# A change to a kernel

A Trainium2 kernel in raw Bass. Each change is traced through the code before it is run; then its result is given, and at the end why.

## The inputs

From the reference program:

~~~python
D_MODEL = 1024
BATCH = 1
SEQ = 256
DEPTH = 1
D_MIX = D_MODEL
ATTN_HEADS = 8
HEAD_DIM = 64
D_ATTN = ATTN_HEADS * HEAD_DIM
CONV_GROUPS = 8
D_CONV = D_MIX - D_ATTN
CONV_WIDTH = 3
IDX_HEADS = 8
IDX_DIM = 64
MAX_TOPK = 256
Q_BLOCK = 128
PEER_HEADS = 8
PEER_KEYS = 128
PEER_EXPERTS = PEER_KEYS * PEER_KEYS
PEER_HALF = 128
PEER_QDIM = 2 * PEER_HALF
PEER_TOPK = 16
EPS = 1e-6
SPLITS = [D_ATTN, D_ATTN, D_ATTN, D_CONV, D_CONV, D_CONV, IDX_HEADS * IDX_DIM, IDX_DIM, IDX_HEADS]
D_IN = sum(SPLITS)
DEPTH_2 = 2
N_Q_HEADS = 8
N_KV_HEADS = 2
ATTN_WIDTH = N_Q_HEADS * HEAD_DIM
KV_WIDTH = N_KV_HEADS * HEAD_DIM
WINDOW = 128
ATTN_BLOCK = 128
GMLP_GROUPS = 4
GMLP_GROUP_DIM = 128
GMLP_WIDTH = GMLP_GROUPS * GMLP_GROUP_DIM
CHUNK = 128
SPLITS_2 = (ATTN_WIDTH, KV_WIDTH, KV_WIDTH, ATTN_WIDTH,
          GMLP_WIDTH, GMLP_WIDTH, GMLP_WIDTH, D_MODEL, D_MODEL)
IN_WIDTH = sum(SPLITS_2)
ALPHA = (2 * DEPTH_2) ** 0.25
BETA = (8 * DEPTH_2) ** -0.25
LN_EPS = 1e-5
def setup_inputs(seed=0):
    out = dict(first_inputs(seed))
    for name, value in second_inputs(seed + 1).items():
        if name != "x":
            out[name + "_2"] = value
    return out
def setup_inputs(seed=0):
    import zlib
    import numpy as np
    out = dict(_drawn_inputs(seed))
    spreads = {}
    factors = {'norm2_w': 3.552,
     'q_norm_w': 8.0,
     'k_norm_w': 8.0,
     'conv_b': 8.0,
     'attn_out_norm_w': 4.049,
     'conv_out_norm_w': 4.512,
     'b_in_2': 8.0,
     'attn_sinks_2': 58.396,
     'gmlp_ln_g_2': 64.0,
     'gmlp_ln_b_2': 64.0,
     'b_spatial_2': 29.177,
     'b_out_2': 3.041}
    for name, (base, spread) in spreads.items():
        noise = np.random.default_rng([zlib.crc32(name.encode()), seed]).standard_normal(out[name].shape)
        drawn = base * np.exp(spread * noise) if base else spread * noise
        out[name] = __import__('jax').numpy.asarray(drawn.astype(out[name].dtype))
    for name, factor in factors.items():
        out[name] = (out[name] * factor).astype(out[name].dtype)
    return out
~~~

## The kernel

This version passes the check below. Parts that the changes do not touch are left out, as marked.

~~~python
from contextlib import ExitStack
import concourse.bass as bass
from concourse import mybir
ALU = mybir.AluOpType
ACT = mybir.ActivationFunctionType
AX = mybir.AxisListType.X
F32 = mybir.dt.float32
I32 = mybir.dt.int32
U32 = mybir.dt.uint32
P = 128
T = 256
NT = T // P
D = 1024
KC = D // P
HEADS, DH = 8, 64
HC = HEADS * DH // P
# ... lines 17 to 19 left out
EXPERT_HEADS, KEYS, PICKS = 8, 128, 16
LAYERS = 2
ALPHA = (2 * LAYERS) ** 0.25
# ... lines 23 to 40 stand in the diff
def head1(h):
    return 2 * (h % 4) + h // 4
class Chain:
    def __init__(self, eng, sem, spare=None):
        self.eng, self.sem, self.base, self.n, self.spare = eng, sem, 0, 0, spare
    def mark(self, ins):
        self.n += 1
        ins.then_inc(self.sem, 1)
    def wait(self):
        self.eng.wait_ge(self.sem, self.base + self.n)
# ... lines 51 to 61 left out
def build(nc, a, out):
    ctx = ExitStack()
    with ctx:
        def sb(name, shape, dt=F32):
# ... lines 66 to 79 stand in the diff
        mod = sb("mod", [P, 48])
        gain = sb("gain", [P, KC])
        eps = sb("eps", [P, 2])
        ident = sb("ident", [P, P])
        ones = sb("ones", [P, P])
# ... lines 85 to 99 left out
            def take(self, n):
                self.at += n
                assert self.at <= self.ap.shape[1]
                return self.ap[:, self.at - n:self.at]
# ... lines 104 to 109 left out
        cc = r1.take(HC * T).rearrange("p (c t) -> p c t", t=T)
        ytok = r1.take(NT * 512).rearrange("p (n f) -> p n f", n=NT)
        w1 = Area(work[:, :])
        iqT = w1.take(HC * T).rearrange("p (c t) -> p c t", t=T)
        ikT = w1.take(T)
        iw = w1.take(NT * HEADS).rearrange("p (n h) -> p n h", n=NT)
# ... lines 116 to 120 left out
        keep = [w1.take(P), w1.take(T)]
        u = w1.take(HC * (T + 2)).rearrange("p (c t) -> p c t", t=T + 2)
        cb = w1.take(HC * T).rearrange("p (c t) -> p c t", t=T)
# ... lines 124 to 130 stand in the diff
        s_cur = w3.take(2 * KEYS).rearrange("p (s k) -> p s k", s=2)
        s_left = w3.take(2 * KEYS).rearrange("p (s k) -> p s k", s=2)
# ... lines 133 to 152 left out
        r4 = Area(flat)
        qT = r4.take(HC * T).rearrange("p (c t) -> p c t", t=T)
# ... lines 155 to 167 stand in the diff
        xb = w4.take(KC * T).rearrange("p (c t) -> p c t", t=T)
        res = w4.take(KC * T).rearrange("p (c t) -> p c t", t=T)
        bias8 = w4.take(HEADS * T).rearrange("p (h k) -> p h k", k=T)
        sq2 = w4.take(KC * T).rearrange("p (c t) -> p c t", t=T)
        pj = ctx.enter_context(nc.psum_tensor("pj", [P, 2, 512], F32))
        aux = ctx.enter_context(nc.psum_tensor("aux", [P, 6, 512], F32))
        h2_tok = [pj[:, :, :].rearrange("p b n -> p (b n)"), aux[:, 0:2, :].rearrange("p b n -> p (b n)")]
        x_loaded, c_loaded, cols_loaded, par_loaded = sem("x_loaded"), sem("c_loaded"), sem("cols_loaded"), sem("par_loaded")
        w_loaded = [sem(f"w_loaded{s}") for s in range(RING)]
        ada_loaded = [sem(f"ada_loaded{s}") for s in range(ADA_RING)]
        ada_used = sem("ada_used")
        pool_chain, dve_chain, act_chain = sem("pool_chain"), sem("dve_chain"), sem("act_chain")
        pool_spare, dve_spare = sem("pool_spare"), sem("dve_spare")
# ... lines 181 to 184 left out
        std_ready = sem("std_ready")
        h_ready = sem("h_ready")
        h_scaled = sem("h_scaled")
        proj = sem("proj")
        taken_act, taken_dve = sem("taken_act"), sem("taken_dve")
        idx_raw, idx_relu, idx_score, idx_causal, keep_ready = (
            sem("idx_raw"), sem("idx_relu"), sem("idx_score"), sem("idx_causal"), sem("keep_ready"))
        qk_sq, qk_sum, qk_std, qk_ready = sem("qk_sq"), sem("qk_sum"), sem("qk_std"), sem("qk_ready")
        u_ready, conv_y, conv_sq, conv_sum, conv_std, conv_done = (
            sem("u_ready"), sem("conv_y"), sem("conv_sq"), sem("conv_sum"), sem("conv_std"), sem("conv_done"))
        def at(l, per, k):
            return k if l is None else l * per + k
        names = ("logits", "negmax", "probs", "p_turned", "p_out", "summed", "y_ready",
# ... lines 198 to 204 stand in the diff
        u_loaded = [sem(f"u_loaded{s}") for s in range(ROWS)]
        v_loaded = [sem(f"v_loaded{s}") for s in range(ROWS)]
        u_used, v_used = sem("u_used"), sem("v_used")
        peer_out, peer_turned, x_ready = sem("peer_out"), sem("peer_turned"), sem("x_ready")
        bias_iota, bias_lin, bias_ready = sem("bias_iota"), sem("bias_lin"), sem("bias_ready")
        vn_ready, vn_std, vn_stat = sem("vn_ready"), sem("vn_std"), sem("vn_stat")
        mixed, yg_ready, gated = sem("mixed"), sem("yg_ready"), sem("gated")
        xb_ready = sem("xb_ready")
# ... lines 213 to 226 stand in the diff
        def bank_free(pe, m, l=None):
            if l is None:
                if m >= 2:
                    own = OWN_1[m - 2]
                    pe.wait_ge({"a": taken_act, "d": taken_dve}[own], OWN_1[:m - 1].count(own))
            elif m >= 2:
                own = OWN_2[m - 2]
                n = OWN_2[:m - 1].count(own)
                if own == "a":
                    pe.wait_ge(taken_act, l * A2 + A1 + n)
                else:
                    pe.wait_ge(taken_dve, l * D2 + D1 + n)
        def w_wait(eng, n, l=None):
            if l is None:
# ... lines 241 to 247 stand in the diff
            return qn[64 * (h // 4):64 * (h // 4) + 64, h % 4, t * P:(t + 1) * P]
        def k1(h, s):
# ... lines 250 to 259 left out
        def logit_bank(t, h):
            return aux[:, h // 4, (h % 4) * P:(h % 4 + 1) * P] if t == 0 else \
                aux[:, 2 + h // 2, (h % 2) * T:(h % 2 + 1) * T]
        block = ctx.enter_context(nc.Block())
# ... lines 264 to 307 stand in the diff
        @block.gpsimd
        def _(pool):
# ... lines 310 to 313 left out
            pool.memset(ones[:, :], 1.0).then_inc(const_ready, 1)
            pool.memset(zeros[:, 0:1], 0.0).then_inc(u_used, ROWS)
            pool.memset(zeros[:, 1:], 0.0).then_inc(v_used, ROWS)
            def load_ada(n):
                if n >= ADA_RING:
                    pool.wait_ge(ada_used, n - ADA_RING + 1)
                pool.dma_start(ada[:, n % ADA_RING, :], a["w_ada"][n]) \
                    .then_inc(ada_loaded[n % ADA_RING], 16)
            for n in range(ADA_RING):
                load_ada(n)
            pool.memset(mean[:, :], 1.0 / D).then_inc(const_ready, 1)
# ... lines 325 to 329 left out
                               pattern=[[0, DH]], channel_multiplier=-1).then_inc(const_ready, 1)
            pool.affine_select(out=blk[:, DH:], in_=blk[:, DH:], compare_op=ALU.is_ge, fill=0.0, base=-DH,
# ... lines 332 to 346 stand in the diff
                pool.tensor_tensor(u[:, c, 2:], u[:, c, 2:], cc[:, c, :], ALU.mult).then_inc(u_ready, 1)
            for c in range(HC):
                y, tmp = cc[:, c, :], sq[:, 4 + c, :]
# ... lines 350 to 357 left out
                pool.wait_ge(taken_act, base + 8 + c + 1)
                pool.tensor_tensor(y, y, cb[:, c, :], ALU.mult).then_inc(conv_y, 1)
# ... lines 360 to 378 left out
            pool.affine_select(out=bias8[:, :, :], in_=bias8[:, :, :], compare_op=ALU.is_ge, fill=MASKED,
                               base=-1, pattern=[[0, HEADS], [1, T]], channel_multiplier=-1).then_inc(bias_ready, 1)
# ... lines 381 to 388 left out
        def _(act):
            chain = Chain(act, act_chain)
            act.dma_start(cbc, a["c"].partition_broadcast(P).rearrange("p o d -> p (o d)")).then_inc(c_loaded, 16)
            act.dma_start(cols[:, :], a["cols"]).then_inc(cols_loaded, 16)
# ... lines 393 to 399 stand in the diff
            act.wait_ge(c_loaded, 16)
            nc.scalar.activation(cbc, cbc, ACT.Silu).then_inc(c_silu, 1)
            act.wait_ge(x_loaded, 16)
            for c in range(KC):
                nc.scalar.activation(sq[:, c, :], xT[:, c, :], ACT.Square).then_inc(squares, 1)
            act.wait_ge(const_ready, 2)
            act.wait_ge(sums, 1)
            nc.scalar.activation(rstd[:, :], aux[:, 0, 0:T], ACT.Sqrt, bias=eps[:, 0:1], scale=1.0 / D).then_inc(std_ready, 1)
            for c in range(KC):
                act.wait_ge(h_scaled, c + 1)
                nc.scalar.activation(hT[:, c, :], hT[:, c, :], ACT.Identity, bias=mod[:, c:c + 1]).then_inc(h_ready, 1)
            taken = [0]
            def take(dst, func=ACT.Copy, l=None, cols_=slice(0, T), sq_to=None, **kw):
                m = taken[0]
                taken[0] += 1
                if l is None:
                    act.wait_ge(proj, m + 1)
                else:
                    act.wait_ge(proj, l * M2 + (M1 + m + 1))
                if sq_to is not None:
                    nc.scalar.activation(sq_to, pj[:, m % 2, cols_], ACT.Square).then_inc(qk_sq, 1)
                nc.scalar.activation(dst, pj[:, m % 2, cols_], func, **kw).then_inc(taken_act, 1)
# ... lines 422 to 473 left out
            for c in range(HC):
                act.wait_ge(conv_y, c + 1)
                nc.scalar.activation(sq[:, c, :], cc[:, c, :], ACT.Square).then_inc(conv_sq, 1)
            act.wait_ge(conv_sum, 1)
            nc.scalar.activation(rstd[:, :], aux[:, 4, 0:T], ACT.Sqrt, bias=eps[:, 0:1], scale=1.0 / 512).then_inc(conv_std, 1)
            taken[0] += 8
            for c in range(KC):
                act.wait_ge(taken_dve, c + 1)
                nc.scalar.activation(sq[:, c, :], xT[:, c, :], ACT.Square).then_inc(squares, 1)
            act.wait_ge(sums, 2)
            nc.scalar.activation(rstd[:, :], aux[:, 5, 0:T], ACT.Sqrt, bias=eps[:, 0:1], scale=1.0 / D).then_inc(std_ready, 1)
# ... lines 485 to 509 stand in the diff
                taken[0] = 0
                def col(n):
                    return lcol[:, bass.ds(l, 1), n:n + 1].rearrange("p o n -> p (o n)")
# ... lines 513 to 541 left out
                nc.scalar.activation(rstd[:, :], aux[:, 1, 0:T], ACT.Sqrt, bias=eps[:, 1:2]).then_inc(ln_std, 1)
                for c in range(KC):
                    act.wait_ge(ln_scaled, l * KC + (c + 1))
                    nc.scalar.activation(xT[:, c, :], res[:, c, :], ACT.Identity, bias=col(LNB + c)).then_inc(x_ready, 1)
        @block.tensor
        def _(pe):
# ... lines 548 to 577 stand in the diff
            for k in range(KC):
                ins = mm(pj[:, m % 2, 0:T], w[:, k, 0:P], hT[:, k, :], start=(k == 0), stop=(k == KC - 1))
            ins.then_inc(proj, 1)
# ... lines 581 to 585 left out
            ins.then_inc(proj, 1)
            pe.wait_ge(taken_act, 5)
            for t in range(NT):
                for h in range(HEADS):
                    r = slice(64 * (h // 4), 64 * (h // 4) + 64)
# ... lines 591 to 598 stand in the diff
                for b in range(2):
# ... lines 600 to 615 stand in the diff
                        ins = mm(logit_bank(t, h), q(h, t), k(h, (t + 1) * P), start=True, stop=True)
                        if h % (4 >> t) == (4 >> t) - 1:
                            ins.then_inc(s["logits"], 1)
            def turn_p(s, buf, l=None):
                for t in range(NT):
                    pe.wait_ge(s["probs"], at(l, NT * HEADS, (t + 1) * HEADS))
# ... lines 622 to 627 left out
            def sum_v(s, buf, v, l=None):
                for t in range(NT):
                    pe.wait_ge(s["p_out"], at(l, 6, 2 if t == 0 else 6))
# ... lines 631 to 634 left out
            def turn_y(s, y, l=None):
                for t in range(NT):
                    pe.wait_ge(s["y_ready"], at(l, NT, t + 1))
                    for c in range(HC):
                        ins = nc.tensor.transpose(aux[:, 2 + t, c * P:(c + 1) * P], y[:, t, c * P:(c + 1) * P], ident[:, :])
                    ins.then_inc(s["y_turned"], 1)
            pe.wait_ge(qk_ready, 2)
# ... lines 642 to 650 stand in the diff
            for c in range(HC):
                ins = mm(aux[:, 4, 0:T], ones[:, :], sq[:, c, :], start=(c == 0), stop=(c == HC - 1))
# ... lines 653 to 683 stand in the diff
                       start=True, stop=False, skip_group_check=True)
                with pe.Fori(0, EXPERT_HEADS // 2) as i:
# ... lines 686 to 700 left out
                    ins.then_inc(peer_turned, 1)
            with pe.Fori(0, LAYERS) as l:
# ... lines 703 to 741 stand in the diff
                    for g in range(4):
                        o = aux[:, 4 + t, g * P:(g + 1) * P]
# ... lines 744 to 760 stand in the diff
                ins.then_inc(means, 1)
# ... lines 762 to 766 left out
        def _(dve):
# ... lines 768 to 770 left out
            def ada_tiles(lo, hi):
                for n in range(lo, hi):
                    dve.wait_ge(ada_loaded[n % ADA_RING], 16 * (n // ADA_RING + 1))
                    tile = ada[:, n % ADA_RING, :]
                    v.tensor_tensor_reduce(tile, tile, cbc, 1.0, 0.0, ALU.mult, ALU.add, mod[:, n:n + 1]).then_inc(ada_used, 1)
                dve.wait_ge(ada_used, hi)
                chain.link(v.tensor_tensor(mod[:, lo:hi], mod[:, lo:hi], cols[:, B_ADA + lo:B_ADA + hi], ALU.add))
            def part(n):
                return mod[:, n * KC:(n + 1) * KC]
            def norm(n, weight, scale):
# ... lines 781 to 784 left out
                for c in range(KC):
                    v.scalar_tensor_tensor(hT[:, c, :], xT[:, c, :], gain[:, c:c + 1], rstd[:, :], ALU.mult, ALU.mult).then_inc(h_scaled, 1)
            dve.wait_ge(c_silu, 1)
            dve.wait_ge(cols_loaded, 32)
# ... lines 789 to 795 stand in the diff
                    dve.wait_ge(idx_relu, 2 * t + h // (4 >> t) + 1)
                    w, r = iw[:, t, head1(h):head1(h) + 1], probs(relu, t, h)
# ... lines 798 to 802 left out
            for t in range(NT):
                dve.wait_ge(idx_causal, t + 1)
                for n in range(TOPK // 8):
                    src = score[t] if n == 0 else left[t]
                    chain.link(v.max(top8[:, :], src))
# ... lines 808 to 819 stand in the diff
                    if l is not None:
# ... lines 821 to 828 left out
            def over_sums(s, y, t, l=None):
                chain.link(v.reciprocal(ssum[:, t, :], ssum[:, t, :]))
                dve.wait_ge(s["summed"], at(l, NT, t + 1))
# ... lines 832 to 834 left out
            for t in range(NT):
                dve.wait_ge(att1["probs"], (t + 1) * HEADS)
# ... lines 837 to 839 left out
            for t in range(NT):
# ... lines 841 to 846 stand in the diff
                v.scalar_tensor_tensor(cc[:, c, :], cc[:, c, :], cols[:, CNV_W + c:CNV_W + c + 1], rstd[:, :], ALU.mult, ALU.mult) \
                    .then_inc(conv_done, 1)
            for c in range(KC):
                m = M1 - 2 * EXPERT_HEADS - KC + c
                dve.wait_ge(proj, m + 1)
                v.scalar_tensor_tensor(xT[:, c, :], pj[:, m % 2, 0:T], mod[:, 2 * KC + c:2 * KC + c + 1], xT[:, c, :], ALU.mult, ALU.add) \
# ... lines 853 to 859 stand in the diff
                for half in range(2):
                    hs = slice(8 * half, 8 * half + 8)
# ... lines 862 to 867 left out
            def route(par, i, g):
                dve.wait_ge(s_taken, 2 * i + (g + 1))
# ... lines 870 to 920 left out
            with dve.Fori(0, LAYERS) as l:
# ... lines 922 to 971 left out
                for c in range(KC):
                    m = A2 + 2 * KC + c
                    dve.wait_ge(xb_ready, l * KC + (c + 1))
                    dve.wait_ge(proj, l * M2 + (M1 + m + 1))
                    v.scalar_tensor_tensor(res[:, c, :], pj[:, m % 2, 0:T], col(BOUT + c), xb[:, c, :], ALU.add, ALU.add).then_inc(taken_dve, 1)
                dve.wait_ge(means, l + 1)
                for c in range(KC):
                    v.tensor_tensor(res[:, c, :], res[:, c, :], aux[:, 0, 0:T], ALU.subtract).then_inc(centred, 1)
# ... lines 980 to 984 left out
def kernel(**inputs):
    import numpy as np
# ... lines 987 to 995 stand in the diff
    part = {n: w_in[:, 512 * i:512 * i + 512] for i, n in enumerate(["q", "k", "v", "cb", "cc", "cx", "iq"])}
    ik, iw = w_in[:, 3584:3648], w_in[:, 3648:3656]
    w2, b2 = x["w_in_2"], x["b_in_2"]
    order = np.concatenate([np.arange(64) + 64 * h for c in range(4) for h in (c, c + 4)])
    order1 = np.concatenate([np.arange(DH) + DH * head1(h) for h in range(HEADS)])
    at2 = dict(k=512, v=640, za=768, ug=1280, vg=1792, zg=2304, ga=2816, gg=3840, end=4864)
    def cut(z, n, width):
        return z[..., at2[n]:at2[n] + width]
    arrays = {
# ... lines 1005 to 1026 stand in the diff
        "sink": x["attn_sinks_2"].reshape(1, -1),
        "lcol": np.stack([np.concatenate([col(z) for z in (b2[l][order], b2[l][512:640], cut(b2[l], "ug", 512), cut(b2[l], "zg", 512),
# ... lines 1029 to 1039 left out
    done = run_bass_kernel_spmd(nc, [{"in_" + n: z for n, z in arrays.items()}], core_ids=[0])
    return done.results[0]["out_T"].reshape(D, T).T.reshape(1, T, D)
~~~

## The check

Each version is built for the chip and then run in the instruction-level simulator with its race detector on. The run must end, and the outputs must be finite and agree with the reference within bounds. A version can fail by a data race, a semaphore race, a deadlock, NaN or inf, wrong values, a read of memory that it has not written, or a refusal by the build. The simulator fills memory that was never written with NaN and refuses most reads of bytes that still belong to an earlier tile. The race detector takes semaphore waits and drains, with what follows from them, as order. Queue order serves between TensorE's matmuls and transposes, except in the row-tile case below; on another engine it does not order a compute instruction's write after an earlier compute instruction's read, whatever the distance. It also counts as data races, when nothing orders them, two engines on one PSUM bank and 32-partition quadrant, reads included; two matmuls from different row tiles of one tiling mode into one bank and quadrant; and two Pool instructions in which different Q7 cores both read or both write the same 16 partitions, the cores being counted from each operand's start partition. A wait on an engine's compute instruction covers its earlier compute instructions. Most reads of SBUF or PSUM bytes last written under another tensor's name are refused, padding included.

## Change 1, to the kernel above

~~~diff
--- before.py
+++ after.py
@@ -23,18 +23,32 @@
 RMS_EPS, LN_EPS = 1e-6, 1e-5
 LOW = -3.0e38
 MASKED = -1.0e30
-RING = 4
-WTILE = KC * 512
+RING = 8
+WUNIT = KC * 256
 ADA_RING = 5
 ADA_TILES = 6 * D // P
 ROWS = 8
 N1W, N2W, B_ADA, CONV_W, CONV_B, ATT_W, CNV_W, Q_W, K_W, COLS = 0, 8, 16, 64, 76, 80, 84, 88, 89, 90
 BQ, BK, BUG, BZG, BZA, BGA, BGG, BOUT, LNG, LNB, LCOLS = 0, 4, 5, 9, 13, 17, 25, 33, 41, 49, 57
 RV, RVG, RSP, LROWS = 0, 128, 640, 1152
-TILES_1 = ["iq", "idx", "q", "k", "v", "cc", "cx", "cb", "out0", "out1", "wq0", "wq1", "wq2", "wq3", "sub"]
-TILES_2 = ["q", "kv", "vg", "ug", "zg", "za", "ga0", "ga1", "gg0", "gg1",
-           "ba0", "ba1", "bg0", "bg1", "out0", "out1"]
-N1, N2 = len(TILES_1), len(TILES_2)
+def halves(name, n=512, chunks=KC, width=256):
+    return [(name, at, min(width, n - at), chunks) for at in range(0, n, width)]
+UNITS_1 = halves("iq") + [("idx", 0, 136, KC)]
+for name in ("q", "k", "v", "cc", "cx", "cb"):
+    UNITS_1 += halves(name)
+UNITS_1 += halves("out", D)
+MIX_UNITS = len(UNITS_1)
+for h in range(0, EXPERT_HEADS, 2):
+    UNITS_1 += [("sub", h * 2 * KEYS, 4 * KEYS, 1), ("wq", h * 256, 256, KC), ("wq", h * 256 + 256, 256, KC)]
+UNITS_2 = halves("q") + [("k", 0, P, KC), ("v", 0, P, KC)] + halves("vg") + halves("ug") + halves("zg") + halves("za") + \
+    halves("ga", D) + halves("gg", D) + halves("ba", D, HC) + halves("bg", D, HC) + halves("out", D)
+N1, N2 = len(UNITS_1), len(UNITS_2)
+def starts(units):
+    at = [0]
+    for _, _, width, chunks in units:
+        at.append(at[-1] + width * chunks)
+    return at
+AT_1, AT_2 = starts(UNITS_1), starts(UNITS_2)
 ROUTE_STEPS = 24
 LAYER_STEPS = 32
 assert N2 % RING == 0
@@ -66,14 +80,14 @@
             return ctx.enter_context(nc.sbuf_tensor(name, shape, dt))
         def sem(name):
             return ctx.enter_context(nc.semaphore(name))
-        wring = sb("wring", [P, RING, WTILE])
+        wring = sb("wring", [P, RING, WUNIT])
         rows = sb("rows", [P, 2 * ROWS, D])
         xT = sb("xT", [P, KC, T])
         hT = sb("hT", [P, KC, T])
         work = sb("work", [P, 8192])
         wsT = sb("wsT", [P, LAYERS * 4, P])
         lnv = sb("lnv", [P, LAYERS, 2, 512])
-        brow = sb("brow", [1, LAYERS, LROWS])
+        pq = sb("pq", [P, 2, 2, T])
         sink = sb("sink", [P, LAYERS, HEADS])
         cols = sb("cols", [P, COLS])
         lcol = sb("lcol", [P, LAYERS, LCOLS])
@@ -124,7 +138,7 @@
         yaT = iqT
         relu = p_buf
         w2 = Area(work[:, :])
-        pqT = w2.take(2 * EXPERT_HEADS * T).rearrange("p (c t) -> p c t", t=T)
+        w2.take(4096)
         s_all = w2.take(NT * EXPERT_HEADS * 2 * KEYS).rearrange("p (g k) -> p g k", k=2 * KEYS)
         w3 = Area(work[:, :])
         diag = w3.take(PICKS * P).rearrange("p (j q) -> p j q", q=P)
@@ -155,13 +169,15 @@
         kT = r4.take(T)
         v2 = r4.take(NT * P).rearrange("p (n f) -> p n f", n=NT)
         vg = r4.take(NT * 512).rearrange("p (n f) -> p n f", n=NT)
-        p2_buf = [r4.take(HEADS * P), r4.take(HEADS * T)]
+        p2 = r4.take(HEADS * (P + T))
+        p2_buf = [p2[:, 0:HEADS * P], p2[:, HEADS * P:]]
         pt2_buf = [r4.take(HEADS * P), r4.take(HEADS * T)]
         za = r4.take(HC * T).rearrange("p (c t) -> p c t", t=T)
         ug = r4.take(HC * T).rearrange("p (c t) -> p c t", t=T)
         zg = r4.take(HC * T).rearrange("p (c t) -> p c t", t=T)
         ytok2 = r4.take(NT * 512).rearrange("p (n f) -> p n f", n=NT)
-        sgg = r4.take(KC * T).rearrange("p (c t) -> p c t", t=T)
+        sgg = p2[:, 0:KC * T].rearrange("p (c t) -> p c t", t=T)
+        brow = r4.take(LAYERS * LROWS)[0:1].rearrange("o (l n) -> o l n", l=LAYERS)
         ya2T = qT
         sga = hT
         w4 = Area(work[:, :])
@@ -198,7 +214,9 @@
                  "y_sq", "y_std", "y_turned", "y_done", "sink_in", "sink_exp")
         att1 = {s: sem(f"att1_{s}") for s in names}
         att2 = {s: sem(f"att2_{s}") for s in names}
+        queries, queries_out = sem("queries"), sem("queries_out")
         expert_scores, scores_out = sem("expert_scores"), sem("scores_out")
+        brow_loaded = sem("brow_loaded")
         h2_turned = sem("h2_turned")
         s_taken, routed, gate_exp, dots_act, diag_ready = (
             sem("s_taken"), sem("routed"), sem("gate_exp"), sem("dots_act"), sem("diag_ready"))
@@ -213,14 +231,21 @@
         means, centred, centred_sq, variances, ln_std, ln_scaled = (
             sem("means"), sem("centred"), sem("centred_sq"), sem("variances"), sem("ln_std"), sem("ln_scaled"))
         stored = sem("stored")
-        OWN_1 = ["a"] * (4 + 2 + 4 + 4 + NT + 4 + 4 + 4) + ["d"] * 8 + ["a"] * 16
+        OWN_1 = ["a"] * (4 + 2 + 4 + 4 + NT + 4 + 4 + 4) + ["d"] * 8
         OWN_2 = ["a"] * (4 + 1 + 1 + NT + 4 + 4 + 4 + 8 + 8) + ["d"] * 24
         M1, M2 = len(OWN_1), len(OWN_2)
         assert M1 % 2 == 0 and M2 % 2 == 0
-        PER_1 = {"idx": 2, "v": NT, "sub": 0}
-        PER_2 = {"kv": 2, "vg": NT}
-        DONE_1 = [sum(PER_1.get(x, 4) for x in TILES_1[:n + 1]) for n in range(N1)]
-        DONE_2 = [sum(PER_2.get(x, 4) for x in TILES_2[:n + 1]) for n in range(N2)]
+        def done(units, token_major):
+            n, out = 0, []
+            for name, at, width, _ in units:
+                if name in token_major:
+                    n += NT if at else 0
+                else:
+                    n += {"idx": 2, "v": 1}.get(name, width // P)
+                out.append(n)
+            return out
+        DONE_1 = done(UNITS_1[:MIX_UNITS], ("v",))
+        DONE_2 = done(UNITS_2, ("vg",))
         assert DONE_1[-1] == M1 and DONE_2[-1] == M2
         A1, D1 = OWN_1.count("a"), OWN_1.count("d")
         A2, D2 = OWN_2.count("a"), OWN_2.count("d")
@@ -241,7 +266,8 @@
                 eng.wait_ge(w_loaded[n % RING], 16 * (n // RING + 1))
             else:
                 eng.wait_ge(w_loaded[(N1 + n) % RING], l * (16 * N2 // RING) + 16 * ((N1 + n) // RING + 1))
-        def w_slot(n, width, l=None, chunks=KC):
+        def w_slot(n, l=None):
+            _, _, width, chunks = (UNITS_1 if l is None else UNITS_2)[n]
             s = n % RING if l is None else (N1 + n) % RING
             return wring[:, s, 0:chunks * width].rearrange("p (k n) -> p k n", n=width)
         def q1(h, t):
@@ -264,44 +290,29 @@
         @block.sync
         def _(sp):
             sp.dma_start(xT[:, :, :], a["xT"].rearrange("c p t -> p c t")).then_inc(x_loaded, 16)
-            width = {"idx": KC * 136, "sub": 2 * EXPERT_HEADS * KEYS}
-            order = {n: i for i, n in enumerate(["iq", "q", "k", "v", "cc", "cx", "cb"])}
-            for n, name in enumerate(TILES_1):
+            for n, (name, at, width, chunks) in enumerate(UNITS_1):
+                if n == 0:
+                    sp.wait_ge(ada_used, 8)
                 if n >= RING:
-                    sp.wait_ge(proj, DONE_1[n - RING])
-                if n == 2:
-                    sp.wait_ge(ada_used, 10)
-                if name in order:
-                    src = a["w_in"][order[name]]
-                elif name == "idx":
-                    src = a["w_idx"]
-                elif name.startswith("out"):
-                    src = a["w_out"][int(name[3:])]
-                elif name.startswith("wq"):
-                    src = a["wq"][int(name[2:])]
-                else:
-                    src = a["subkeys"]
-                sp.dma_start(wring[:, n % RING, 0:width.get(name, WTILE)], src).then_inc(w_loaded[n % RING], 16)
-            main = ["q", "vg", "ug", "zg", "za", "ga0", "ga1", "gg0", "gg1"]
+                    was = n - RING
+                    if was < MIX_UNITS:
+                        sp.wait_ge(proj, DONE_1[was])
+                    elif UNITS_1[was][0] == "wq":
+                        sp.wait_ge(queries, UNITS_1[was][1] // P + 2)
+                    else:
+                        sp.wait_ge(expert_scores, UNITS_1[was][1] // (2 * KEYS) + 2)
+                sp.dma_start(wring[:, n % RING, 0:width * chunks], a["w1"][:, AT_1[n]:AT_1[n + 1]]).then_inc(w_loaded[n % RING], 16)
+            sp.wait_ge(queries, 2 * EXPERT_HEADS)
+            sp.wait_ge(expert_scores, EXPERT_HEADS)
             with sp.Fori(0, LAYERS) as l:
-                for j, name in enumerate(TILES_2):
-                    slot = (N1 + j) % RING
-                    if j >= RING:
-                        sp.wait_ge(proj, l * M2 + (M1 + DONE_2[j - RING]))
-                    elif j < RING - 1:
-                        sp.wait_ge(proj, l * M2 + DONE_1[N1 - RING + j])
+                for n, (name, at, width, chunks) in enumerate(UNITS_2):
+                    slot = (N1 + n) % RING
+                    if n >= RING:
+                        sp.wait_ge(proj, l * M2 + (M1 + DONE_2[n - RING]))
                     else:
-                        sp.wait_ge(proj, l * M2 + M1)
-                        sp.wait_ge(expert_scores, NT * 4)
-                    if name in main:
-                        src, n = a["w_in2"][bass.ds(l, 1), main.index(name)], WTILE
-                    elif name == "kv":
-                        src, n = a["w_kv2"][bass.ds(l, 1), 0], KC * 256
-                    elif name[0] == "b":
-                        src, n = a["w_br2"][bass.ds(l, 1), 2 * (name[1] == "g") + int(name[2])], WTILE // 2
-                    else:
-                        src, n = a["w_out2"][bass.ds(l, 1), int(name[3:])], WTILE
-                    sp.dma_start(wring[:, slot, 0:n], src.rearrange("o p n -> (o p) n")).then_inc(w_loaded[slot], 16)
+                        sp.wait_ge(proj, l * M2 + (M1 + DONE_2[n - RING + N2] - M2))
+                    sp.dma_start(wring[:, slot, 0:width * chunks],
+                                 a["w2"][bass.ds(l, 1), :, AT_2[n]:AT_2[n + 1]].rearrange("o p n -> (o p) n")).then_inc(w_loaded[slot], 16)
             sp.wait_ge(x_ready, KC * (1 + LAYERS))
             sp.dma_start(out.rearrange("c p t -> p c t"), xT[:, :, :]).then_inc(stored, 16)
             sp.wait_ge(stored, 16)
@@ -332,15 +343,17 @@
                                pattern=[[0, DH]], channel_multiplier=1).then_inc(const_ready, 1)
             pool.iota(count16[:, :], pattern=[[1, PICKS]], base=0, channel_multiplier=0).then_inc(const_ready, 1)
             pool.memset(u[:, :, 0:2], 0.0).then_inc(const_ready, 1)
-            pool.wait_ge(par_loaded, 64)
+            pool.wait_ge(par_loaded, 48)
             pool.affine_select(out=wsT[:, :, :], in_=wsT[:, :, :], compare_op=ALU.is_ge, fill=0.0, base=0,
                                pattern=[[0, LAYERS * 4], [1, P]], channel_multiplier=-1).then_inc(const_ready, 1)
-            for n in range(ADA_RING, 5 * KC + ADA_RING):
+            for n in range(ADA_RING, 3 * KC + ADA_RING):
                 load_ada(n)
             for t in range(NT):
                 pool.wait_ge(idx_score, t + 1)
                 pool.affine_select(out=score[t], in_=score[t], compare_op=ALU.is_ge, fill=LOW, base=t * P,
                                    pattern=[[-1, (t + 1) * P]], channel_multiplier=1).then_inc(idx_causal, 1)
+            for n in range(3 * KC + ADA_RING, 5 * KC + ADA_RING):
+                load_ada(n)
             base = 4 + 2 + 4 + 4 + NT
             for c in range(HC):
                 pool.wait_ge(taken_act, base + 4 + c + 1)
@@ -393,7 +406,6 @@
             act.dma_start(wsT[:, :, :], a["wsT"].rearrange("g s t -> s g t")).then_inc(par_loaded, 16)
             act.dma_start(lnv[:, :, :, :].rearrange("p l k f -> p (l k f)"),
                           a["lnv"].partition_broadcast(P).rearrange("p o d -> p (o d)")).then_inc(par_loaded, 16)
-            act.dma_start(brow[:, :, :].rearrange("o l n -> o (l n)"), a["brow"]).then_inc(par_loaded, 16)
             act.dma_start(sink[:, :, :].rearrange("p l h -> p (l h)"),
                           a["sink"].partition_broadcast(P).rearrange("p o d -> p (o d)")).then_inc(par_loaded, 16)
             act.dma_start(lcol[:, :, :], a["lcol"]).then_inc(cols_loaded, 16)
@@ -485,25 +497,41 @@
             for c in range(KC):
                 act.wait_ge(h_scaled, KC + c + 1)
                 nc.scalar.activation(hT[:, c, :], hT[:, c, :], ACT.Identity, bias=mod[:, 3 * KC + c:3 * KC + c + 1]).then_inc(h_ready, 1)
-            for c in range(2 * EXPERT_HEADS):
-                take(pqT[:, c, :])
-            for n in range(NT * 4):
-                act.wait_ge(expert_scores, n + 1)
-                nc.scalar.copy(s_all[:, 2 * n:2 * n + 2, :].rearrange("p g k -> p (g k)"), aux[:, 4 + n % 2, :]).then_inc(scores_out, 1)
-            for t in range(NT):
-                with act.Fori(0, EXPERT_HEADS // 2) as i:
+            def next_head(g):
+                nc.scalar.copy(s_cur[:, :, :].rearrange("p s k -> p (s k)"),
+                               s_all[:, bass.ds(g, 1), :].rearrange("p o k -> p (o k)")).then_inc(s_taken, 1)
+            for h in range(EXPERT_HEADS):
+                for s in range(2):
+                    act.wait_ge(queries, 2 * h + s + 1)
+                    if h >= 2:
+                        act.wait_ge(expert_scores, h - 1)
+                    nc.scalar.copy(pq[:, h % 2, s, :], aux[:, 4 + s, 0:T]).then_inc(queries_out, 1)
+                act.wait_ge(expert_scores, h + 1)
+                nc.scalar.copy(s_all[:, h::EXPERT_HEADS, :], aux[:, h % 2, :].rearrange("p (n k) -> p n k", n=NT)).then_inc(scores_out, 1)
+                if h == 0:
+                    act.wait_ge(scores_out, 1)
+                    next_head(0)
+            act.wait_ge(scores_out, EXPERT_HEADS)
+            for t in range(NT):
+                def heads(i, last=False):
                     for par in range(2):
                         g = t * EXPERT_HEADS + par
-                        act.wait_ge(scores_out, NT * 4)
-                        nc.scalar.copy(s_cur[:, :, :].rearrange("p s k -> p (s k)"),
-                                       s_all[:, bass.ds(2 * i + g, 1), :].rearrange("p o k -> p (o k)")).then_inc(s_taken, 1)
                         act.wait_ge(routed, 2 * i + (g + 1))
                         nc.scalar.activation(gate, top, ACT.Exp, bias=negtop, accum_out=gate_sum).then_inc(gate_exp, 1)
+                        if not (last and par):
+                            next_head(2 * i + (g + 1))
                         act.wait_ge(u_used, i * (2 * PICKS) + ((g + 1) * PICKS + ROWS))
                         nc.scalar.activation(act_dots, dots, ACT.Gelu_apprx_tanh).then_inc(dots_act, 1)
+                trips = EXPERT_HEADS // 2 - (t == NT - 1)
+                with act.Fori(0, trips) as i:
+                    heads(i)
+                if t == NT - 1:
+                    heads(trips, last=True)
             for t in range(NT):
                 act.wait_ge(v_used, (t + 1) * EXPERT_HEADS * PICKS + ROWS)
                 act.wait_ge(u_used, NT * EXPERT_HEADS * PICKS + ROWS)
+                if t == NT - 1:
+                    act.dma_start(brow.rearrange("o l n -> o (l n)"), a["brow"]).then_inc(brow_loaded, 16)
                 for b in range(2):
                     nc.scalar.copy(peer_tok[:, t, b * 512:(b + 1) * 512], aux[:, 2 + 2 * t + b, :]).then_inc(peer_out, 1)
             with act.Fori(0, LAYERS) as l:
@@ -548,30 +576,47 @@
             mm = nc.tensor.matmul
             chunk = [0]
             tile = [0]
-            def next_tile(width, l=None, chunks=KC):
+            def next_unit(l=None):
                 n = tile[0]
                 tile[0] += 1
                 w_wait(pe, n, l)
-                return w_slot(n, width, l, chunks)
+                return w_slot(n, l)
             def x_of(src):
                 return lambda k: src[:, k, :]
-            def whole(src, n, width=512, l=None, chunks=KC):
-                w = next_tile(width, l, chunks)
-                for j in range(n):
-                    m = chunk[0]
-                    chunk[0] += 1
-                    bank_free(pe, m, l)
-                    for k in range(chunks):
-                        ins = mm(pj[:, m % 2, 0:T], w[:, k, j * P:(j + 1) * P], src(k), start=(k == 0), stop=(k == chunks - 1))
-                    ins.then_inc(proj, 1)
+            def whole(src, n, l=None):
+                for _ in range(n):
+                    w = next_unit(l)
+                    chunks, width = w.shape[1], w.shape[2]
+                    for j in range(width // P):
+                        m = chunk[0]
+                        chunk[0] += 1
+                        bank_free(pe, m, l)
+                        for k in range(chunks):
+                            ins = mm(pj[:, m % 2, 0:T], w[:, k, j * P:(j + 1) * P], src(k), start=(k == 0), stop=(k == chunks - 1))
+                        ins.then_inc(proj, 1)
+            def token_major(src, bias=None, l=None):
+                m = chunk[0]
+                chunk[0] += NT
+                for half in range(2):
+                    w = next_unit(l)
+                    for t in range(NT):
+                        if half == 0:
+                            bank_free(pe, m + t, l)
+                        o = pj[:, (m + t) % 2, half * 256:half * 256 + 256]
+                        for k in range(KC):
+                            ins = mm(o, src[:, k, t * P:(t + 1) * P], w[:, k, :], start=(k == 0), stop=(k == KC - 1 and bias is None))
+                        if bias is not None:
+                            ins = mm(o, ones[0:1, :], bias(half * 256, 256), start=False, stop=True)
+                        if half == 1:
+                            ins.then_inc(proj, 1)
             pe.wait_ge(const_ready, 7)
             pe.wait_ge(squares, KC)
             for c in range(KC):
                 ins = mm(aux[:, 0, 0:T], ones[:, :], sq[:, c, :], start=(c == 0), stop=(c == KC - 1))
             ins.then_inc(sums, 1)
             pe.wait_ge(h_ready, KC)
-            whole(x_of(hT), 4)
-            w = next_tile(136)
+            whole(x_of(hT), 2)
+            w = next_unit()
             m = chunk[0]
             chunk[0] += 2
             bank_free(pe, m)
@@ -591,8 +636,8 @@
                     ins = mm(logit_bank(t, h), iqT[r, h % 4, t * P:(t + 1) * P], ikT[r, 0:(t + 1) * P], start=True, stop=True)
                     if h % (4 >> t) == (4 >> t) - 1:
                         ins.then_inc(idx_raw, 1)
-            whole(x_of(hT), 4)
-            whole(x_of(hT), 4)
+            whole(x_of(hT), 2)
+            whole(x_of(hT), 2)
             def qk_sums(n):
                 pe.wait_ge(qk_sq, 4 * n + 4)
                 pe.wait_ge(idx_relu, 2 + 2 * n)
@@ -600,16 +645,9 @@
                     mm(aux[:, 2 * n + b, :], blk[:, :], sq[:, 4 * n + 2 * b:4 * n + 2 * b + 2, :].rearrange("p c t -> p (c t)"),
                        start=True, stop=True).then_inc(qk_sum, 1)
             qk_sums(0)
-            w = next_tile(512)
-            for t in range(NT):
-                m = chunk[0]
-                chunk[0] += 1
-                bank_free(pe, m)
-                for k in range(KC):
-                    ins = mm(pj[:, m % 2, :], hT[:, k, t * P:(t + 1) * P], w[:, k, :], start=(k == 0), stop=(k == KC - 1))
-                ins.then_inc(proj, 1)
+            token_major(hT)
             qk_sums(1)
-            whole(x_of(hT), 4)
+            whole(x_of(hT), 2)
             def logits(s, q, k, l=None):
                 for t in range(NT):
                     for h in range(HEADS):
@@ -642,9 +680,9 @@
             pe.wait_ge(idx_relu, 6)
             pe.wait_ge(qk_std, 4)
             logits(att1, q1, k1)
-            whole(x_of(hT), 4)
+            whole(x_of(hT), 2)
             turn_p(att1, p_buf)
-            whole(x_of(hT), 4)
+            whole(x_of(hT), 2)
             sum_v(att1, pt_buf, lambda h, k: v1[:, k, head1(h) * DH:(head1(h) + 1) * DH])
             turn_y(att1, ytok)
             pe.wait_ge(conv_sq, HC)
@@ -653,31 +691,38 @@
             ins.then_inc(conv_sum, 1)
             pe.wait_ge(att1["y_done"], NT * HC)
             pe.wait_ge(conv_done, HC)
-            for n in range(2):
-                whole(lambda k: yaT[:, k, :] if k < HC else cc[:, k - HC, :], 4)
+            whole(lambda k: yaT[:, k, :] if k < HC else cc[:, k - HC, :], 4)
             pe.wait_ge(squares, 2 * KC)
             for c in range(KC):
                 ins = mm(aux[:, 5, 0:T], ones[:, :], sq[:, c, :], start=(c == 0), stop=(c == KC - 1))
             ins.then_inc(sums, 1)
             pe.wait_ge(h_ready, 2 * KC)
-            for n in range(4):
-                whole(x_of(hT), 4)
-            w = next_tile(KEYS, chunks=2 * EXPERT_HEADS)
-            pe.wait_ge(taken_act, A1)
-            for t in range(NT):
-                for n in range(4):
-                    i = 4 * t + n
-                    if i >= 2:
-                        pe.wait_ge(scores_out, i - 1)
-                    for j in range(4):
-                        hp = 4 * n + j
-                        ins = mm(aux[:, 4 + i % 2, j * KEYS:(j + 1) * KEYS], pqT[:, hp, t * P:(t + 1) * P], w[:, hp, :], start=True, stop=True)
-                    ins.then_inc(expert_scores, 1)
-            pe.wait_ge(scores_out, NT * 4)
-            for t in range(NT):
+            def turn_h2(t):
                 for c in range(KC):
                     ins = nc.tensor.transpose(h2_tok[t][:, c * P:(c + 1) * P], hT[:, c, t * P:(t + 1) * P], ident[:, :])
                 ins.then_inc(h2_turned, 1)
+            for h in range(EXPERT_HEADS):
+                if h % 2 == 0:
+                    sub = next_unit()
+                w = next_unit()
+                for s in range(2):
+                    if h:
+                        pe.wait_ge(queries_out, 2 * h + s - 1)
+                    for k in range(KC):
+                        ins = mm(aux[:, 4 + s, 0:T], w[:, k, s * P:(s + 1) * P], hT[:, k, :], start=(k == 0), stop=(k == KC - 1))
+                    ins.then_inc(queries, 1)
+                pe.wait_ge(queries_out, 2 * h + 2)
+                if h >= 2:
+                    pe.wait_ge(scores_out, h - 1)
+                for t in range(NT):
+                    for s in range(2):
+                        ins = mm(aux[:, h % 2, (2 * t + s) * KEYS:(2 * t + s + 1) * KEYS], pq[:, h % 2, s, t * P:(t + 1) * P],
+                                 sub[:, 0, (2 * (h % 2) + s) * KEYS:(2 * (h % 2) + s + 1) * KEYS], start=True, stop=True)
+                ins.then_inc(expert_scores, 1)
+                if h == 0:
+                    turn_h2(0)
+            pe.wait_ge(scores_out, EXPERT_HEADS)
+            turn_h2(1)
             for t in range(NT):
                 for b in range(2):
                     mm(aux[:, 2 + 2 * t + b, :], zeros[:, :], hT[:, 0:2, :].rearrange("p c t -> p (c t)"),
@@ -703,39 +748,29 @@
                 chunk[0], tile[0] = 0, 0
                 pe.wait_ge(x_ready, l * KC + KC)
                 pe.wait_ge(const_ready, 10)
+                pe.wait_ge(brow_loaded, 16)
                 def bias_row(n, width):
                     return brow[:, bass.ds(l, 1), n:n + width].rearrange("o l n -> o (l n)")
-                whole(x_of(xT), 4, l=l)
-                w = next_tile(256, l)
+                whole(x_of(xT), 2, l)
+                whole(x_of(xT), 1, l)
+                w = next_unit(l)
                 m = chunk[0]
-                chunk[0] += 2
+                chunk[0] += 1
                 bank_free(pe, m, l)
-                for k in range(KC):
-                    ins = mm(pj[:, m % 2, 0:T], w[:, k, 0:P], xT[:, k, :], start=(k == 0), stop=(k == KC - 1))
+                for t in range(NT):
+                    for k in range(KC):
+                        mm(pj[:, m % 2, t * P:(t + 1) * P], xT[:, k, t * P:(t + 1) * P], w[:, k, :], start=(k == 0), stop=False)
+                    ins = mm(pj[:, m % 2, t * P:(t + 1) * P], ones[0:1, :], bias_row(RV, P), start=False, stop=True)
                 ins.then_inc(proj, 1)
-                bank_free(pe, m + 1, l)
-                for t in range(NT):
-                    for k in range(KC):
-                        mm(pj[:, (m + 1) % 2, t * P:(t + 1) * P], xT[:, k, t * P:(t + 1) * P], w[:, k, P:2 * P], start=(k == 0), stop=False)
-                    ins = mm(pj[:, (m + 1) % 2, t * P:(t + 1) * P], ones[0:1, :], bias_row(RV, P), start=False, stop=True)
-                ins.then_inc(proj, 1)
-                w = next_tile(512, l)
-                for t in range(NT):
-                    m = chunk[0]
-                    chunk[0] += 1
-                    bank_free(pe, m, l)
-                    for k in range(KC):
-                        mm(pj[:, m % 2, :], xT[:, k, t * P:(t + 1) * P], w[:, k, :], start=(k == 0), stop=False)
-                    mm(pj[:, m % 2, :], ones[0:1, :], bias_row(RVG, 512), start=False, stop=True).then_inc(proj, 1)
+                token_major(xT, lambda at, n: bias_row(RVG + at, n), l)
                 pe.wait_ge(taken_act, l * A2 + (A1 + 6))
                 logits(att2, q2, k2, l)
-                whole(x_of(xT), 4, l=l)
-                whole(x_of(xT), 4, l=l)
+                whole(x_of(xT), 2, l)
+                whole(x_of(xT), 2, l)
                 turn_p(att2, p2_buf, l)
-                whole(x_of(xT), 4, l=l)
+                whole(x_of(xT), 2, l)
                 sum_v(att2, pt2_buf, lambda h, k: v2[:, k, (h // 4) * DH:(h // 4 + 1) * DH], l)
-                for n in range(2):
-                    whole(x_of(xT), 4, l=l)
+                whole(x_of(xT), 4, l)
                 turn_y(att2, ytok2, l)
                 for t in range(NT):
                     pe.wait_ge(vn_ready, l * NT + (t + 1))
@@ -744,17 +779,13 @@
                         mm(o, vg[:, t, g * P:(g + 1) * P], wsT[:, bass.ds(l * 4 + g, 1), :].rearrange("p o t -> p (o t)"), start=True, stop=False)
                         ins = mm(o, ones[0:1, :], bias_row(RSP + g * P, P), start=False, stop=True)
                     ins.then_inc(mixed, 1)
-                for n in range(2):
-                    whole(x_of(xT), 4, l=l)
+                whole(x_of(xT), 4, l)
                 pe.wait_ge(att2["y_done"], l * NT + NT)
-                for n in range(2):
-                    whole(x_of(ya2T), 4, l=l, chunks=HC)
+                whole(x_of(ya2T), 4, l)
                 pe.wait_ge(yg_ready, l * NT + NT)
-                for n in range(2):
-                    whole(x_of(ug), 4, l=l, chunks=HC)
+                whole(x_of(ug), 4, l)
                 pe.wait_ge(gated, l * KC + KC)
-                for n in range(2):
-                    whole(x_of(sga), 4, l=l)
+                whole(x_of(sga), 4, l)
                 pe.wait_ge(taken_dve, l * D2 + (D1 + 3 * KC))
                 for c in range(KC):
                     ins = mm(aux[:, 0, 0:T], mean[:, :], res[:, c, :], start=(c == 0), stop=(c == KC - 1))
@@ -789,7 +820,7 @@
             ada_tiles(0, 2 * KC)
             dve.wait_ge(x_loaded, 16)
             norm(0, N1W, 1)
-            ada_tiles(2 * KC, 5 * KC)
+            ada_tiles(2 * KC, 3 * KC)
             dve.wait_ge(taken_act, 6)
             for t in range(NT):
                 for h in range(HEADS):
@@ -808,12 +839,14 @@
                     chain.link(v.match_replace(left[t], top8[:, :], src, LOW))
                 chain.link(v.tensor_tensor(keep[t], score[t], left[t], ALU.is_gt))
                 v.tensor_scalar(keep[t], keep[t], 1.0, -MASKED, ALU.subtract, ALU.mult).then_inc(keep_ready, 1)
+            ada_tiles(3 * KC, 4 * KC)
             for n, (z, w) in enumerate(((qn, Q_W), (kn, K_W))):
                 dve.wait_ge(qk_std, 2 * n + 2)
                 r = sq[:, 4 * n:4 * n + 4, :].rearrange("p c t -> p (c t)")
                 z = z.rearrange("p c t -> p (c t)")
                 chain.link(v.reciprocal(r, r))
                 v.scalar_tensor_tensor(z, z, cols[:, w:w + 1], r, ALU.mult, ALU.mult).then_inc(qk_ready, 1)
+            ada_tiles(4 * KC, 5 * KC)
             def mask_logits(s, buf, bias, t, l=None):
                 for h in range(HEADS):
                     dve.wait_ge(s["logits"], at(l, 6, 2 * t + h // (4 >> t) + 1))
@@ -841,6 +874,7 @@
                 dve.wait_ge(att1["y_std"], t + 1)
                 chain.link(v.reciprocal(ystat[:, t, 1:2], ystat[:, t, 1:2]))
                 v.tensor_scalar(ytok[:, t, :], ytok[:, t, :], ystat[:, t, 1:2], None, ALU.mult).then_inc(att1["y_ready"], 1)
+            ada_tiles(5 * KC, 6 * KC)
             dve.wait_ge(conv_std, 1)
             chain.link(v.reciprocal(rstd[:, :], rstd[:, :]))
             for c in range(HC):
@@ -853,7 +887,6 @@
                     .then_inc(taken_dve, 1)
             dve.wait_ge(taken_dve, KC)
             norm(1, N2W, 4)
-            ada_tiles(5 * KC, 6 * KC)
             def flat2(ap):
                 return ap.rearrange("p s k -> p (s k)")
             def top16(src, rest, values, index):
@@ -987,9 +1020,12 @@
     import concourse.bacc as bacc
     from concourse.bass_utils import run_bass_kernel_spmd
     x = {k: np.ascontiguousarray(z) for k, z in inputs.items()}
-    def tiles(w, width=512):
-        k, n = w.shape
-        return w.reshape(k // P, P, n // width, width).transpose(2, 1, 0, 3).reshape(n // width, P, -1)
+    def units(plan, w):
+        out = []
+        for name, at, width, chunks in plan:
+            z = w[name][:, at:at + width]
+            out.append(z.reshape(chunks, P, width).transpose(1, 0, 2).reshape(P, chunks * width))
+        return np.concatenate(out, 1)
     def col(z):
         return z.reshape(-1, P).T
     w_in = x["w_in"]
@@ -1005,22 +1041,17 @@
         "xT": x["x"][0].T.reshape(KC, P, T),
         "c": x["c"],
         "w_ada": x["w_ada"].T.reshape(ADA_TILES, P, D),
-        "w_in": np.concatenate([tiles(part[n]) for n in ("iq", "q", "k", "v", "cc", "cx", "cb")]),
-        "w_idx": tiles(np.concatenate([ik, ik, iw], 1), 136)[0],
-        "w_out": tiles(np.concatenate([x["w_out"][:512][order1], x["w_out"][512:]])),
-        "wq": tiles(x["peer_wq"]),
-        "subkeys": x["peer_subkeys"].reshape(2 * EXPERT_HEADS, KEYS, P).transpose(2, 0, 1).reshape(P, -1),
+        "w1": units(UNITS_1, part | {
+            "idx": np.concatenate([ik, ik, iw], 1), "out": np.concatenate([x["w_out"][:512][order1], x["w_out"][512:]]),
+            "wq": x["peer_wq"],
+            "sub": x["peer_subkeys"].reshape(2 * EXPERT_HEADS, KEYS, P).transpose(2, 0, 1).reshape(P, -1)}),
         "peer_u": x["peer_u"],
         "peer_v": x["peer_v"],
         "cols": np.concatenate([col(x["norm1_w"]), col(x["norm2_w"]), col(x["b_ada"]), col(x["conv_w"].reshape(-1)), col(x["conv_b"]),
                                 col(x["attn_out_norm_w"][order1]), col(x["conv_out_norm_w"]),
                                 col(np.concatenate([x["q_norm_w"]] * 2)), col(np.concatenate([x["k_norm_w"]] * 2))], 1),
-        "w_in2": np.stack([np.concatenate([tiles(w2[l][:, order]), tiles(cut(w2[l], "vg", 512)), tiles(cut(w2[l], "ug", 512)),
-                                           tiles(cut(w2[l], "zg", 512)), tiles(cut(w2[l], "za", 512)),
-                                           tiles(cut(w2[l], "ga", D)), tiles(cut(w2[l], "gg", D))]) for l in range(LAYERS)]),
-        "w_kv2": np.stack([tiles(w2[l][:, 512:768], 256) for l in range(LAYERS)]),
-        "w_br2": np.stack([np.concatenate([tiles(x["w_branch_attn_2"][l]), tiles(x["w_branch_gmlp_2"][l])]) for l in range(LAYERS)]),
-        "w_out2": np.stack([tiles(x["w_out_2"][l]) for l in range(LAYERS)]),
+        "w2": np.stack([units(UNITS_2, {n: cut(w2[l], n, z) for n, z in dict(k=P, v=P, vg=512, ug=512, zg=512, za=512, ga=D, gg=D).items()} | {
+            "q": w2[l][:, order], "ba": x["w_branch_attn_2"][l], "bg": x["w_branch_gmlp_2"][l], "out": x["w_out_2"][l]}) for l in range(LAYERS)]),
         "wsT": x["w_spatial_2"].reshape(LAYERS * 4, P, P).transpose(0, 2, 1),
         "lnv": np.stack([x["gmlp_ln_g_2"], x["gmlp_ln_b_2"]], 1).reshape(1, -1),
         "brow": np.concatenate([cut(b2, "v", 128), cut(b2, "vg", 512), x["b_spatial_2"].reshape(LAYERS, -1)], 1).reshape(1, -1),
~~~

### Trace

**Step 1. The diff, hunk by hunk.**
- Constants: `RING` 4 to 8, `WUNIT = KC * 256`. Unit lists replace tiles, with column offsets `AT_1`, `AT_2`.
- Allocation: `wring` is reshaped, `brow` leaves its own tensor, `pq` is added.
- Areas: `pqT` becomes a bare `w2.take(4096)`. `sgg` aliases `p2`. `brow` is taken from `r4`.
- Semaphores: `queries`, `queries_out`, `brow_loaded`. `OWN_1` loses 16 entries, and `DONE_1`, `DONE_2` come from `done()`.
- `w_slot` takes its width from the unit.
- SP: loads per unit, waits on `proj`, `queries`, `expert_scores`.
- Pool: `par_loaded` 48, ada loads split at `3 * KC + ADA_RING`.
- ACT: `brow` DMA moved, expert queries per head, `next_head`, peeled last trip.
- PE: `next_unit`, `whole`, `token_major`, the per-head query loop, the layer-2 loop.
- DVE: ada tiles moved among the indexer and attention steps.
- Host: `w1` and `w2` arrays.

**Step 2. Space.** `wring` was 4*4096 floats and is 8*2048, the same. `pq` adds 1024 floats (4 KiB) per partition. The old `brow` reserved 2304 floats, so the total shrinks. `r4` takes 1024+256+256+1024+3072+3072+3*1024+1024+2304 = 15104 of 16384 columns. It fits.

**Step 3. Unit counts and asserts.** `UNITS_1`: iq 0,1; idx 2; q 3,4; k 5,6; v 7,8; cc 9,10; cx 11,12; cb 13,14; out 15 to 18. `MIX_UNITS` = 19, and four groups of three give `N1` = 31. `UNITS_2` is 2+1+1+2+2+2+2+4+4+4+4+4 = 32, and 32 % 8 = 0. `M1` = 28 + 8 = 36. `done()` gives 4+2+4+4+2+4+4+4+8 = 36, so the assert holds.

**Step 4. Query handshake.** Does head 1 overwrite bank 4 while ACT reads it? For h=1, s=0 PE waits `queries_out` 2+0-1 = 1, the copy of (0,0); for s=1 it waits 2. For h=2, ACT waits `expert_scores` 1 before it rewrites `pq[:, 0]`, and PE waits `scores_out` 1 before it rewrites bank 0. For h=7 the counts are 13, 14, then 16; `scores_out` 6 frees bank 1. Each wait names exactly the earlier user. Banks 4 and 5 had held the conv and second norm sums, whose ACT reads lead through `conv_done` and `h_ready` to PE.

**Step 5. `turn_h2(0)` into `pj`.** The last readers of `pj` are the DVE `taken_dve` instructions. `dve.wait_ge(taken_dve, KC)` precedes `norm(1, ...)`, then `h_scaled`, then `h_ready` 2*KC, which PE waits for. `turn_h2(1)` into banks 0 and 1 waits `scores_out` 8.

**Step 6. `brow` and `sgg`.** `brow` lies in `rows` at columns 12800 to 15104, in the ring of fetched rows. Its DMA is issued after `v_used` and `u_used` reach their final 264, and PE waits `brow_loaded` 16 before `bias_row`. `sgg` over `p2`: ACT fills it after a gg `proj`, which PE raises after `turn_p`, so the transposes that read `p2_buf` are complete. PE's `gated` wait protects the next trip.

**Step 7. ada order.** Pool loads tiles up to 28 before the causal masks; tile 28 needs `ada_used` 24, which `ada_tiles(2 * KC, 3 * KC)` supplies. The next range ends at tile 44, needing 40, which DVE gives before attention. The loads of tiles 45 to 47 are in left-out lines, so their position relative to the moved `ada_tiles(5 * KC, 6 * KC)` is not decided here.

**Step 8. When is a ring slot released?** SP does `sp.wait_ge(proj, DONE_1[was])` with `was = n - 8`. Running `done()`: iq 2, 4; idx 6; q 8, 10; k 12, 14. For v, `n += NT if at else 0` gives 14 for unit 7 (at 0) and 16 for unit 8. Trips: n=8 waits 2, n=10 waits 6, n=14 waits 14. For n=15, `was` is 7 and SP waits `proj` 14.

Does `proj` = 14 say that unit 7 has been read? It is raised by the last matmul of unit 6. After that PE runs `qk_sums(0)` and only then `token_major(hT)`, whose half 0 calls `next_unit()`, gets slot 7, and reads `w[:, k, :]` for t=0 and t=1. Only half 1 does `ins.then_inc(proj, 1)`. No increment follows the half-0 matmuls before 15.

**Step 9. Can something else order it?** SP's earlier waits reach at most 14. Its only other wait here was `ada_used` 8 at n=0. So unit 15 (the first `out` unit, width 256, 8 chunks, the whole 2048 columns) may be written to `wring[:, 7, :]` while PE reads or has yet to read unit 7. Nothing on the printed page joins them. The right count for freeing unit 7 would be at least 15.

PE still has `qk_sums(0)`, `bank_free` waits and 16 fp32 matmuls to do, while the Trainium skill's DMA page puts a transfer's fixed cost near 2 µs. An overlap is likely even in time, and the missing order is there on every schedule.

**Step 10. The semaphore beside it.** Both DMAs raise `w_loaded[7]`. `proj` 14 does not imply that PE has passed its wait for 16 for unit 7, so the second DMA's increments are unordered with that wait. The same DMA page warns that two DMAs in flight on one semaphore can satisfy an early wait. This is a second face of the same fault. In the ordinary timeline unit 7 landed long before, and the DMA's data writes come before its increments.

**Step 11. The same hole in layer 2.** `UNITS_2` has vg at units 4 and 5. `DONE_2[4]` is 6, equal to `DONE_2[3]`, and unit 12 is loaded into that slot after `proj` = M1 + 6, before vg's first half is read. It comes later.

**Step 12. `token_major` itself.** Two groups in one bank, columns 0:256 then 256:512: the second `start=True` clears bits of a finished group, and its data stays. `bank_free` is called for each t at half 0. This part is sound.

**Step 13. Weighing.** The premature release of unit 7's slot is certain and comes early in the first block. The forecast is a data race between SP's DMA write of unit 15 and PE's reads of unit 7 in `wring` slot 7. The unordered increment on `w_loaded[7]` ranks second as the reported form. Wrong values would only follow if the detector were silent.

Verdict before the run: it fails with a data race (chance of passing: 4 in 100).

### Result

The version failed with a data race.

~~~text
RaceCondition: Single-core race (core 0)
WRITE(wring) without proper synchronization with prior op READ(wring) which is PE instruction #147, but this WRITE is only synchronized with PE instructions through #144. The current op is SDMA packets on HWDGE queue of SP (qSPDynamicHW) engines 0,1,2,3,4,5,6,7,8,9,10,11,12,13,14,15 (#16 on engine 0).
Prior Instruction I-2465 :  PE Matmult wait:S[taken_act]>=13 out=[dt.float32@pj_set:[[1024, 128], [1, 256]]] in=[dt.float32@wring_set+14336:[[16384, 128], [1, 256]], dt.float32@hT_set:[[2048, 128], [1, 128]]] start_tensor_calc=True stop_tensor_calc=False tile_size=(128, 128) tile_position=(0, 0) 
Current Instruction I-77 :  SP DMACopy wait:S[proj]>=14 out=[dt.float32@wring_set+14336:[[16384, 128], [1, 2048]]] in=[dt.float32@in_w1_set+29760:[[56384, 128], [1, 2048]]] queue=qSPDynamicHW mode=Copy oob_is_err=True cce_op=AluOpType.bypass single_packet=False ant_dge_precooked=True  update:S[w_loaded7]+=16
~~~

## Trying a fix

Step 8 found this: SP's `DMACopy` with `wait:S[proj]>=14` is unit 15 of `UNITS_1`, while PE #147, waiting for `taken_act` 13, reads unit 7 in `token_major`. `done()` sets the count; giving each half one increment also mends vg, step 11.

~~~diff
--- before.py
+++ after.py
@@ -240,5 +240,5 @@
             for name, at, width, _ in units:
                 if name in token_major:
-                    n += NT if at else 0
+                    n += 1
                 else:
                     n += {"idx": 2, "v": 1}.get(name, width // P)
~~~

Units 7 and 8 now release at `proj` 15 and 16, vg's at `M1` + 7 and + 8. The first increment of half 1 follows every half-0 read on PE, and also the wait on `w_loaded[7]`. `NT` is 2, so both totals and asserts stay. Unit 8 waits only for `proj` 2, so no cycle arises. The main risk is a later fault that this race hid, likely in left-out Pool or DVE lines. Chance of passing: 78 in 100.

The patched version failed with a data race.

~~~text
PsumBankConflict: PSUM bank conflict (core 0): PE WRITE(pj) and the earlier DVE READ(pj) both use PSUM bank 0, partitions 0-31, and nothing orders them: the earlier instruction is DVE instruction #226 and engine PE is only synchronized with DVE instructions through #221. Two engines may not access one 2048-byte PSUM bank within the same 32-partition quadrant at the same time, reads included and whether or not their bytes overlap (here partitions 0-127 on DVE and 0-127 on PE): the bank is one single-ported RAM per partition and the hardware does not arbitrate. On trn2 the NEFF runs to completion and NRT reports TRAINIUM_NC_ERROR_TYPE_PSUM_COLLISION (NRT_EXEC_COMPLETED_WITH_ERR, code 1004), a colliding read can return corrupted data and a colliding Activation or DVE write is mostly dropped; measured for every pairing of a PE write, an Activation read or write and a DVE read or write in one block, clean across quadrants and across banks. Order the two with a semaphore wait, or put them on different banks. (neuron-cc's scheduler fences such pairs, in a pass concourse does not run; Tile s
~~~

### A second try, on top of the first

The first fault is gone; this message, cut at its end, shows another that it hid. PE writes `pj` bank 0 after DVE read #226, while PE is synchronized with DVE only through #221. The output residual loop on DVE still computes `m = M1 - 2 * EXPERT_HEADS - KC + c`. The change cut the 16 query chunks from `OWN_1`, so `M1` fell from 52 to 36, and `m` starts at 12 instead of 28. DVE therefore waits for `proj` 13 to 20, although the output chunks raise 29 to 36. It can read a bank that PE still fills with earlier chunks, whose `bank_free` waits name `taken_act`. The repair must drop the removed term: `M1 - KC + c` gives 28 to 35, matching the eight "d" entries. A PE-side wait would keep reading wrong chunks. No other printed count subtracts the query chunks.

~~~diff
--- before.py
+++ after.py
@@ -882,5 +882,5 @@
                     .then_inc(conv_done, 1)
             for c in range(KC):
-                m = M1 - 2 * EXPERT_HEADS - KC + c
+                m = M1 - KC + c
                 dve.wait_ge(proj, m + 1)
                 v.scalar_tensor_tensor(xT[:, c, :], pj[:, m % 2, 0:T], mod[:, 2 * KC + c:2 * KC + c + 1], xT[:, c, :], ALU.mult, ALU.add) \
~~~

DVE now waits for `proj` 29 to 36, each raised by the output chunk that it reads, and `bank_free` frees banks 0 and 1 by `taken_dve` from chunk 30 on. Bank parity is unchanged, since 12 and 28 are both even. PE needs `yaT` and `cc` first, which ACT and DVE supply before this loop, so no cycle arises. The expert and layer-2 stages have not yet been reached by a run, and a hidden fault there is the remaining risk. Chance of passing: 80 in 100.

The patched version passed the check.

The run confirms the two edits together; the patched version was not run on a chip. It cures both faults and gives up no part of the change: unit 15 loads one `proj` count later, and DVE again waits for the chunk that it reads. No other printed place needs mending. The first forecast's guess at left-out lines missed: the hidden fault stood in a printed DVE line. That ACT supplies `yaT` rests on left-out lines. The second try is wrong that PE still fills the bank with earlier chunks: DVE waits for `conv_std` before this loop, and that follows all 28 earlier chunks on PE. The PE writes left in conflict are those of the output chunks.

## Why change 1 failed

The rule, stated by the check and the message, is that a write needs order after an earlier read, and a slot's release count must therefore be raised by the unit's last read or later. In the passing kernel one `v` tile was read for both token blocks before its full count. A chip is exposed too: the Trainium skill's architecture page says that engines synchronize only through semaphores and that unsynced access is a real hazard. Whether the bytes would collide in time was not run.

The second fault has its own rule: a reader of a bank must wait for the count of the chunk that it reads, and two engines may not use one PSUM bank and quadrant unordered. Before the change the 16 query chunks stood at the end of `OWN_1`, so subtracting them and `KC` from `M1` gave the first output chunk.

The trace in hindsight. The forecast was right, by the true cause of the first message. Steps 8 and 9 decided it.

One fault was missed: no step recounts `m = M1 - 2 * EXPERT_HEADS - KC + c`. The second run met it as a bank conflict on `pj`. Step 5 leans on that loop without testing it.

The faults in steps 10 and 11 are gone from the patched version: 15 covers the first, and `DONE_2[4]` is now 7. Step 6 on `sgg` rests on left-out ACT lines, and step 7 leaves its doubt open. Step 9's overlap "in time" is a guess.

To carry over. When a weight tile is split into units, check for each unit that its slot-release count is raised by its own last read or later, also where a unit raises none itself. When a total such as `M1` changes, recount every expression built from it.
